# Two-layer hybrid network: gated linear, delta-rule and softmax attention, with feed-forward

A Trainium2 kernel in Tile, and a series of changes to it. Each change is traced through the code, then its result is given.

The kernel runs two blocks of two layers each on 512 tokens, held as four row blocks of 128. `take_n` and `take_t` stream weight tiles through the four-slot tags `wh` and `wl`, and `mm3` forms each product from three matmuls on high and low parts, in one of eight PSUM banks that `bank(role)` hands out as `bufs=1` tags. In `mix2`, `later(n, fn)` queues a step due after `n` ticks; `n_out` and `v_rows` call `tick()` once per k step, and at that rate one pass over the `KT` = 8 weight tiles counts as eight ticks, so the delta-rule inversion and scan are interleaved with projections. After `settle()` empties the queue, a loop over 24 units pipelines `scores`, `weigh`, `values` and `delta_out`. Tile derives the waits for conflicting accesses from the order in which the code writes reads and writes, and `manual_schedule` keeps PE in that order inside its region.

## The inputs

The reference program's inputs, by name, type and shape:

~~~text
x: float32 [1, 512, 1024]
p: float32 [2, 1, 512, 256]
positions: int32 [1, 512]
ln_mix: float32 [2, 1024]
w_in: float32 [2, 1024, 2784]
mla_q_norm: float32 [2, 384]
w_uq: float32 [2, 384, 768]
mla_kv_norm: float32 [2, 256]
w_ukv: float32 [2, 256, 1024]
gla_w_gate_fwd: float32 [2, 16, 256]
gla_b_gate_fwd: float32 [2, 256]
gla_w_gate_bwd: float32 [2, 16, 256]
gla_b_gate_bwd: float32 [2, 256]
gla_out_norm: float32 [2, 128]
w_out: float32 [2, 1024, 1024]
ple_norm: float32 [2, 1024]
w_ple_gate: float32 [2, 1024, 1024]
w_ple_proj: float32 [2, 256, 1024]
final_norm: float32 [1024]
w_in_2: float32 [2, 1024, 3592]
dn_conv_w_2: float32 [2, 4, 1536]
dn_a_log_2: float32 [2, 4]
dn_dt_bias_2: float32 [2, 4]
dn_norm_w_2: float32 [2, 128]
w_out_2: float32 [2, 1024, 1024]
ffn_w_in_2: float32 [2, 1024, 5632]
ffn_conv_w_2: float32 [2, 3, 5632]
ffn_conv_b_2: float32 [2, 5632]
ffn_w_out_2: float32 [2, 2816, 1024]
norm_pre_mix_2: float32 [2, 1024]
norm_post_mix_2: float32 [2, 1024]
norm_pre_ffn_2: float32 [2, 1024]
norm_post_ffn_2: float32 [2, 1024]
~~~

## The kernel

This version passes the check below. Parts that the changes do not touch are left out, as marked.

~~~python
from contextlib import ExitStack
import numpy as np
import concourse.bass as bass
import concourse.tile as tile
from concourse import mybir
F32 = mybir.dt.float32
F32R = mybir.dt.float32r
I32 = mybir.dt.int32
AF = mybir.ActivationFunctionType
ALU = mybir.AluOpType
AX = mybir.AxisListType
PSUM = bass.MemoryType.PSUM
DRAM = bass.MemoryType.DRAM
P = 128
SEQ = 512
NT = SEQ // P
D = 1024
KT = D // P
EPS = 1e-6
LAYERS = 2
D_FF = 2816
NPAIR = D_FF // P
NEG = -1e30
WR, WH, NRT = 2, 4, 4
# ... lines 25 to 29 left out
W_TOTAL = LAYERS * sum(W1_SIZES)
# ... lines 31 to 75 left out
N_GAIN = 13
# ... lines 77 to 80 left out
def body(ctx, tc, a, out, plan, n1=LAYERS, n2=LAYERS, dbg=None):
# ... lines 82 to 84 left out
    def pool(name, stack, bufs=1, **kw):
        return stack.enter_context(tc.tile_pool(name=name, bufs=bufs, reuse_waits="tile", **kw))
# ... lines 87 to 93 left out
    dr = ctx.enter_context(tc.tile_pool(name="dr", bufs=2, space=DRAM))
    psum = ctx.enter_context(tc.tile_pool(name="psum", bufs=1, space=PSUM))
    banks, turn = {}, {}
    def deal(**roles):
        banks.clear()
        banks.update(roles)
    def bank(role):
        b = banks[role]
        i = turn[role] = (turn.get(role, -1) + 1) % len(b)
        return psum.tile([P, 512], F32, tag=f"b{b[i]}", name=f"ps_{role}")
    deal(mm=(0, 1, 2, 3), tr=(4, 5, 6, 7))
    ident = base.tile([P, P], F32, name="ident")
    powm = base.tile([P, 4], F32, name="powm")
    nc.gpsimd.memset(powm, -0.5)
    ones = base.tile([P, 4], F32, name="ones")
# ... lines 109 to 111 left out
    def take(n, pick):
# ... lines 113 to 115 left out
        with tc.high_priority(offset=lead[0]):
            raw = wraw.tile([P, 1024], F32, tag="wr", name="wr", bufs=WR)
            nc.sync.dma_start(raw[:, :n], a["w"][o:o + P * n].rearrange("(p n) -> p n", p=P))
            hi = wts.tile([P, 1024], F32R, tag="wh", name="wh", bufs=WH)
            lo = wts.tile([P, 1024], F32R, tag="wl", name="wl", bufs=WH)
# ... lines 121 to 123 left out
    def take_n(name, l, cols, kts):
        c = len(cols)
        g = max(1, 1024 // c)
        res = []
        for i in range(0, len(kts), g):
            ks = kts[i:i + g]
            def pick(I, ks=ks):
                w = I[name][l][:, cols]
                return np.concatenate([w[k * P:(k + 1) * P] for k in ks], 1)
            hi, lo = take(c * len(ks), pick)
            for j in range(len(ks)):
                res.append((hi[:, j * c:(j + 1) * c], lo[:, j * c:(j + 1) * c]))
        return res
    def take_t(name, l, colsets, kt):
        def pick(I):
            w = I[name][l]
            return np.concatenate(
                [w[k * P:(k + 1) * P][:, c] for c in colsets for k in range(kt)], 1)
# ... lines 142 to 147 left out
    def mm3(ps, l, r, start, stop):
        nc.tensor.matmul(ps, l[0], r[0], start=start, stop=False)
        nc.tensor.matmul(ps, l[0], r[1], start=False, stop=False)
        nc.tensor.matmul(ps, l[1], r[0], start=False, stop=stop)
    def cut(pair, sl):
        return pair[0][:, sl], pair[1][:, sl]
    def tsl(t, n=P):
        return slice(t * n, (t + 1) * n)
    def v4(ap):
        return ap.rearrange("p (t c) -> p t c", t=NT)
    def mid(ap, n):
        return ap.unsqueeze(1).to_broadcast([ap.shape[0], n, ap.shape[1]])
    def end(ap, n):
        return ap.unsqueeze(2).to_broadcast([P, ap.shape[1], n])
    late = []
    def flush():
        with tc.high_priority(offset=0):
            while late:
                late.pop(0)()
    steps = []
    def later(n, fn):
        steps.append([n, fn])
    def tick():
# ... lines 171 to 178 left out
    def settle():
        while steps:
            tick()
    def n_out(w, xk, c, evac, k_outer=False, then={}):
        nk = len(w)
        if k_outer:
            pss = [bank("mm") for _ in range(NT)]
            for k in range(nk):
                for t in range(NT):
                    mm3(pss[t][:, :c], cut(xk[k], tsl(t)), w[k], k == 0, k == nk - 1)
            for t in range(NT):
                evac(t, pss[t])
            return
        for t in range(NT):
            ps = bank("mm")
            for k in range(nk):
                mm3(ps[:, :c], cut(xk[k], tsl(t)), w[k], k == 0, k == nk - 1)
                tick()
            if late:
                late.pop(0)()
            evac(t, ps)
            if t in then:
                then[t]()
# ... lines 202 to 231 left out
    def split(src, hi, lo):
        nc.scalar.copy(hi, src)
        nc.vector.tensor_tensor(lo, src, hi.bitcast(F32), ALU.subtract)
    def split_scaled(src, s, hi, lo):
        nc.scalar.activation(hi, src, AF.Copy, scale=s)
        nc.vector.scalar_tensor_tensor(lo, src, s, hi.bitcast(F32), ALU.mult, ALU.subtract)
    def flip(src, n=NT, role="tr", w=P):
        ps = bank(role)
        for j in range(n):
            nc.tensor.transpose(ps[:w, tsl(j)], src[:, tsl(j, w)], ident)
        return ps
    def rstd(ss, w, inv_n, pl=sml, bufs=4):
        r = pl.tile([P, 4], F32, tag="rstd", name="rstd", bufs=bufs)
        nc.gpsimd.tensor_scalar(r[:, :w], ss, inv_n, EPS, ALU.mult, ALU.add)
        r2 = sml.tile([P, 4], F32, tag="rstd2", name="rstd2")
        nc.gpsimd.tensor_tensor(r2[:, :w], r[:, :w], powm[:, :w], ALU.pow)
        return r2
    def sumsq(src, junk):
        ss = sml.tile([P, 1], F32, tag="ss", name="ss")
        nc.scalar.activation(junk, src, AF.Square, accum_out=ss)
        return ss
    H0, H1 = slice(0, 512), slice(512, 1024)
    def rstd2(halves, junk):
        ss = sml.tile([P, 2], F32, tag="ss2", name="ss2")
        r = sml.tile([P, 2], F32, tag="r2h", name="r2h")
# ... lines 257 to 259 left out
        r2 = sml.tile([P, 1], F32, tag="r2o", name="r2o")
        nc.gpsimd.tensor_tensor(r2, r[:, 1:2], powm[:, :1], ALU.pow)
        return r2
    def load_x(pl, src):
        x = pl.tile([P, NT, D], F32, name="x")
        for t in range(NT):
            nc.sync.dma_start(x[:, t], src[:, t])
        return x
    def gain_row(pl, i):
        g = pl.tile([P, D], F32, tag="gain", name="gain", bufs=2)
        nc.sync.dma_start(g, a["gain"][i:i + 1, :].partition_broadcast(P))
        return g
    def act_tiles():
        xh = [acts.tile([P, 4, SEQ], F32R, tag="xh", name="xh", bufs=2) for _ in range(2)]
        xl = [acts.tile([P, 4, SEQ], F32R, tag="xl", name="xl", bufs=2) for _ in range(2)]
        return xh, xl
    def op_tile(i, name, dt_=F32R):
        return ops.tile([P, 4, SEQ], dt_, tag=f"op{i}", name=name, bufs=2)
    def op_tiles():
        return [op_tile(0, "x2h") for _ in range(2)], [op_tile(1, "x2l") for _ in range(2)]
    def klist(xt):
        xh, xl = xt
        return [(xh[k // 4][:, k % 4], xl[k // 4][:, k % 4]) for k in range(KT)]
    def norm_t(halves, gain, t, xt, pl=wk, bufs=2, r=None):
        xn = [pl.tile([P, 512], F32, tag="xn", name="xn", bufs=bufs) for _ in range(2)]
# ... lines 285 to 288 left out
        def flips():
            for h in range(2):
                ps = flip(xn[h])
                split(v4(ps), xt[0][h][:, :, tsl(t)], xt[1][h][:, :, tsl(t)])
        late.append(flips)
    def two(ap):
        return [ap[:, H0], ap[:, H1]]
    def tmp(n=512):
        return wk.tile([P, 512], F32, tag="th", name="th")[:, :n]
    def rope(src, cs, sn, dst):
        H = src.shape[1]
# ... lines 300 to 305 left out
    def silu2(src, dst, n):
        th = tmp(n)
        nc.scalar.activation(th, src, AF.Tanh, scale=0.5)
        nc.vector.scalar_tensor_tensor(dst, th, 1.0, src, ALU.add, ALU.mult)
    def heads(ap, h=4):
        return ap.rearrange("p (h d) -> p h d", h=h)
    def block1():
        with ExitStack() as c1:
            b1 = pool("b1", c1)
            CS = b1.tile([P, NT, 64], F32, name="CS")
            SN = b1.tile([P, NT, 64], F32, name="SN")
            cst1 = b1.tile([P, 96 + SEQ], F32, name="cst1")
            inv1, scan, diag2 = cst1[:, 0:32], cst1[:, 32:32 + SEQ], cst1[:, 32 + SEQ:96 + SEQ]
            icst1 = b1.tile([P, P], I32, name="icst1")
            amask = [b1.tile([P, NT, P], F32, name=f"amask{i}") for i in range(2)]
            xt = act_tiles()
            with ExitStack() as c0:
                p0 = pool("p0", c0)
                x = p0.tile([P, NT, D], F32, name="x")
# ... lines 325 to 327 left out
                xj = p0.tile([P, D], F32, name="xj")
                def norm0(t):
                    norm_t(two(x[:, t]), g, t, xt, p0, 2, rstd(sumsq(x[:, t], xj), 1, 1.0 / D, p0, 1)[:, 0:1])
# ... lines 331 to 343 left out
                posi = p0.tile([P, NT], I32, name="posi")
                nc.sync.dma_start(posi, a["pos"])
                posf = p0.tile([P, NT], F32, name="posf")
                nc.vector.tensor_copy(posf, posi)
                ang = p0.tile([P, NT, 32], F32, name="ang")
                kk = p0.tile([P, NT, 32], F32, name="kk")
                ki = p0.tile([P, NT, 32], I32, name="ki")
# ... lines 351 to 375 left out
    def rng1(i):
        return np.arange(o1[i], o1[i + 1])
    def first_w(l, kts=range(KT), before=()):
        return [*before, *take_n("w_in", l, np.concatenate([rng1(i) for i in (1, 2, 7, 8)]), kts)]
    def layer1(l, xt, xd, CS, SN, cst, pss):
# ... lines 381 to 383 left out
        with ExitStack() as cl:
# ... lines 385 to 387 left out
            par = pl.tile([P, 4], F32, name="par")
# ... lines 389 to 391 left out
            def gt(tag, n):
                return pc.tile([P, SEQ], F32, tag=tag, name=tag, bufs=n)
            def pair4(i, name):
                return [op_tile(i, name) for _ in range(2)]
            def pairs(hl):
                return [(hl[0][:, k], hl[1][:, k]) for k in range(4)]
            qn = pair4(0, "qn")
            cqh, cql = pair4(1, "cq")
            qr = pl.tile([P, 4, SEQ], F32R, name="qr")
            kr = [pl.tile([P, SEQ], F32R, name=f"kr{i}") for i in range(2)]
            early = pl.tile([P, 2048], F32, tag="vmh", name="early", bufs=1)
# ... lines 403 to 406 left out
            lgr = pl.tile([P, 1024], F32R, name="lgr")
# ... lines 408 to 410 left out
            gqk = pl.tile([P, 4, SEQ], F32, tag="gqk", name="gqk", bufs=1)
            gq, gk = (gqk[:, 0], gqk[:, 1]), (gqk[:, 2], gqk[:, 3])
            gv = pc.tile([P, NT, 512], F32, name="gv")
            sgg = pc.tile([P, NT, 512], F32, name="sgg")
            sga = pl.tile([P, 4, SEQ], F32, name="sga")
            F, B = slice(0, 64), slice(64, 128)
            yt = []
            nbias = pl.tile([P, 4], F32, name="nbias")
# ... lines 419 to 436 left out
            def gla_scale(h):
                b = gs[h]["b"]
                bv = b.rearrange("p (n c) -> p n c", c=64)
                ref = sml.tile([P, 3, 8], F32, tag="ref", name="ref", bufs=2)
# ... lines 441 to 446 left out
                dec = sml.tile([P, 8], F32, tag="dec", name="dec", bufs=3)
# ... lines 448 to 463 left out
            def gla_scores(h):
# ... lines 465 to 469 left out
                A = amask[h % 2]
# ... lines 471 to 478 left out
            def gla_state(h):
# ... lines 480 to 485 left out
                S = pc.tile([P, 8, P], F32, tag="S", name="S", bufs=1)
# ... lines 487 to 497 left out
            def gla_own(h):
                gs[h]["o"] = o = bank("og")
                for t in range(NT):
                    nc.tensor.matmul(o[:, tsl(t)], gs[h]["A"][:, t], gv[:, t, tsl(h)], start=t == 0, stop=False)
            def gla_past(h):
                o, qe, S = (gs[h][n] for n in ("o", "qe", "S"))
                for n in range(8):
                    nc.tensor.matmul(o[tsl(n % 2, 64), tsl(n // 2)], qe[:, tsl(n, 64)], S[:, n],
                                     start=False, stop=n >= 6)
            def gla_norm(h):
                o = gs[h]["o"]
                y = gt("y", 1)
                ss = sml.tile([P, 4], F32, tag="ss4", name="ss4")
# ... lines 511 to 516 left out
            def gla_out(h):
                ps = bank("og")
                for t in range(NT):
                    nc.tensor.transpose(ps[:, tsl(t)], sgg[:, t, tsl(h)], ident)
                split(ps, yt[0][1][:, h], yt[1][1][:, h])
            ckh = pc.tile([P, 2, SEQ], F32R, name="ckh")
            ckl = pc.tile([P, 2, SEQ], F32R, name="ckl")
            def normed(ps, n, gain):
                x = tmp(n)
                r = rstd(sumsq(ps[:, :n], x), 1, 1.0 / n)
                nc.vector.scalar_tensor_tensor(x, ps[:, :n], r[:, 0:1], gain, ALU.mult, ALU.mult)
                return x
            def ev_q(t, ps):
                x = normed(ps, 384, q_gain)
                def flips():
                    pt = flip(x, 3)
                    split(heads(pt[:, :384], 3), cqh[:, 0:3, tsl(t)], cql[:, 0:3, tsl(t)])
                late.append(flips)
            def ev_kv(t, ps):
                x = normed(ps, 256, kv_gain)
                rp = sml.tile([P, 160], F32, tag="rp", name="rp", bufs=1)
# ... lines 538 to 556 left out
            def ev_gg(t, ps):
                silu2(ps, sgg[:, t], 512)
                nc.vector.scalar_tensor_tensor(heads(sgg[:, t]), heads(sgg[:, t]), 0.5, mid(o_gain, 4),
                                               ALU.mult, ALU.mult)
            def do_gqk(j):
                for dst, i, s in ((gq, 4, 0.125), (gk, 5, 1.0)):
                    w, = take_t("w_in", l, [rng(i)[tsl(j)]], KT)
                    t_out(w, xk, lambda ps, d=dst[j], s=s: nc.scalar.activation(d, ps, AF.Copy, scale=s))
            def do_ga(h):
                w, = take_t("w_in", l, [rng(3)[tsl(h)]], KT)
                t_out(w, xk, lambda ps: silu2(ps, sga[:, h], 512))
# ... lines 568 to 571 left out
            def do_qn(hp):
                ws = take_t("w_uq", l, [nope(2 * hp), nope(2 * hp + 1)], 3)
                for i, w in enumerate(ws):
                    t_out(w, cq, lambda ps, h=2 * hp + i: split_scaled(ps, qs, qn[0][:, h], qn[1][:, h]))
# ... lines 576 to 590 left out
            def do_vm():
                vm.append(pl.tile([P, NT, 512], F32R, tag="vmh", name="vmh", bufs=1))
                vm.append(pl.tile([P, NT, 512], F32R, tag="gqk", name="vml", bufs=1))
# ... lines 594 to 636 left out
            def scores(h, hf):
                es = []
                for i in range(2):
# ... lines 640 to 644 left out
                    mx = sml.tile([P, 1], F32, tag="mx", name="mx")
                    nc.vector.tensor_reduce(mx, s, AX.X, ALU.max, negate=True)
                    e = pa.tile([P, 512], F32, tag="e", name="e", bufs=EB)
                    ls = sml.tile([P, 1], F32, tag="ls", name="ls")
# ... lines 649 to 653 left out
            def weigh(es):
                ph = pa.tile([P, NT, 256], F32R, tag="ph", name="ph", bufs=PB)
                pl_ = pa.tile([P, NT, 256], F32R, tag="pl", name="pl", bufs=PB)
                for b in range(2):
                    ps = bank("pt")
                    for j in range(2):
                        for i in range(2):
                            nc.tensor.transpose(ps[:, tsl(2 * j + i)], es[i][:, tsl(2 * b + j)], ident)
                    split(heads(ps, 2), ph[:, 2 * b:2 * b + 2], pl_[:, 2 * b:2 * b + 2])
                return ph, pl_
            def values(h, hf, pp):
# ... lines 665 to 668 left out
                y = pa.tile([P, 256], F32, tag="y", name="y", bufs=2)
# ... lines 670 to 683 left out
        with ExitStack() as co:
# ... lines 685 to 701 left out
            pj = [po.tile([P, NT, 512], F32, name=f"pj{c}") for c in range(2)]
# ... lines 703 to 709 left out
            xn = dr.tile([P, NT, D], F32, tag="xd", name="xd")
            for c in range(2):
                w = take_n("w_ple_gate", l, np.arange(c * 512, c * 512 + 512), range(KT))
                def ev(t, ps, c=c):
# ... lines 714 to 718 left out
                    if c == 1:
                        with tc.high_priority(offset=150):
                            if last:
                                xn_ = [po.tile([P, 512], F32, tag="xn", name="xn", bufs=4) for _ in range(2)]
# ... lines 723 to 732 left out
    def rng2(i):
        return np.arange(o2[i], o2[i + 1])
    def z_w(l, j):
        two_ = [rng2(i)[2 * j:2 * j + 2] for i in (7, 8)]
        return take_n("w_in_2", l, np.concatenate([rng2(6)[j * 256:j * 256 + 256], *two_]), range(KT))
    def block2(xt, xd, pss):
        with ExitStack() as c2:
            b2 = pool("b2", c2)
            def rt():
                return b2.tile([P, SEQ], F32, tag="rt", name="rt", bufs=NRT)
            par = []
            row = []
            for l in range(LAYERS):
                p_ = b2.tile([P, PAR2], F32, name=f"par2_{l}")
                nc.sync.dma_start(p_, a["par2"][l])
                par.append(p_)
                r_ = b2.tile([P, ROW2], F32, name=f"row2_{l}")
                nc.sync.dma_start(r_, a["row2"][l:l + 1, :].partition_broadcast(P))
                row.append(r_)
            dA = [dr.tile([P, 4, 256], F32, name=f"dA{l}", bufs=1) for l in range(LAYERS)]
            dT = [[dr.tile([P, 4, 256], F32, name=f"dT{l}{i}", bufs=1) for i in range(2)] for l in range(LAYERS)]
            zt = tmp()
            nc.gpsimd.memset(zt, 0.0)
            for l in range(n2):
                for d in dT[l]:
# ... lines 758 to 763 left out
    def mix2(l, rt, xt, par, row, dA, dT, pss):
        lead[0] = 50
        xk = klist(xt)
        rng, o_ = rng2, o2
        with ExitStack() as cm:
            pm = pool(f"pm{l}", cm)
            deal(mm=(0, 1, 2), tr=(3,), d=(4, 5, 6, 7), pv=(4,), qv=(5,), dS=(6, 7), po=(3,),
                 s=(0, 1, 4), pt=(2, 5), o=(3,), mo=(6, 7))
            cst2 = pm.tile([P, CONSTS["cst2"].shape[1]], F32, name="cst2")
            nc.sync.dma_start(cst2, a["cst2"])
            def cc(n):
                return cst2[:, CST2[n][0]:CST2[n][0] + CST2[n][1]]
            def gt(tag, n):
                return pm.tile([P, SEQ], F32, tag=tag, name=tag, bufs=n)
            def dt():
                return gt("dt", 8)
            def s16(nm):
                return pm.tile([P, 4, NT], F32, name=nm)
            def f16(ap):
                return ap.rearrange("p h t -> p (h t)")
            F, B = slice(0, 64), slice(64, 128)
            HF = (F, B)
            def b64(ap):
                return ap.rearrange("p (n c) -> p n c", c=64)
            d_gain, a_log, dt_b = row[:, 0:128], row[:, 128:132], row[:, 132:136]
            half_w = pm.tile([P, 48], F32, name="half_w")
# ... lines 790 to 793 left out
            for j in range(2):
                def ev(t, ps, j=j):
                    zs, th = z[t][:, tsl(j, 256)], tmp(256)
                    hs = slice(2 * j, 2 * j + 2)
                    silu2(ps[:, :256], th if j else zs, 256)
# ... lines 799 to 824 left out
            ea = pm.tile([P, 4], F32, name="ea")
            nc.scalar.activation(ea, a_log, AF.Exp)
            nc.vector.tensor_scalar(ea, ea, -1.0, None, ALU.mult)
            nc.vector.tensor_tensor(graw, sp, end(ea, NT), ALU.mult)
            ngraw = s16("ngraw")
            nc.vector.tensor_scalar(ngraw, graw, -1.0, None, ALU.mult)
            decl = pm.tile([P, 4, NT, 2], F32, name="decl")
            kd, eg = s16("kd"), s16("eg")
            def decays():
                ps = bank("d")
                nc.tensor.matmul(ps[:, 0:16], cc("tri"), f16(graw), start=True, stop=True)
                nc.tensor.matmul(ps[:, 16:32], cc("same"), f16(graw), start=True, stop=True)
                pd = ps[:, 32:64].rearrange("p (h t u) -> p h t u", h=4, u=2)
                for u in range(2):
                    for g in range(2):
                        hs = slice(2 * g, 2 * g + 2)
                        nc.tensor.matmul(pd[:, hs, :, u ^ g], cc("same")[:, 64 * u:64 * u + 1].to_broadcast([P, P]),
                                         graw[:, hs], start=True, stop=True)
                nc.vector.tensor_copy(f16(eg), ps[:, 0:16])
                nc.vector.tensor_tensor(f16(kd), ps[:, 16:32], f16(eg), ALU.subtract)
                nc.scalar.activation(kd, kd, AF.Exp)
                nc.scalar.activation(eg, eg, AF.Exp)
                nc.scalar.activation(decl, pd, AF.Exp)
            later(16, decays)
            ordered = cm.enter_context(ExitStack())
            ordered.enter_context(tc.manual_schedule(engines={mybir.EngineType.PE}))
            def conv_silu(m, ps, dst):
                with tc.high_priority(offset=0):
                    conv_silu_(m, ps, dst)
            def chunks(ap):
                return ap.rearrange("p (t u c) -> p t u c", t=NT, u=2)
            def conv_silu_(m, ps, dst):
                acc = gt("cv", 5)
                nc.scalar.activation(acc, ps, AF.Copy, scale=half_w[:, 4 * m + 3:4 * m + 4])
                for j in range(1, 4):
                    nc.vector.scalar_tensor_tensor(acc[:, j:], ps[:, :SEQ - j], half_w[:, 4 * m + 3 - j:4 * m + 4 - j],
                                                   acc[:, j:], ALU.mult, ALU.add)
                th = tmp()
                nc.scalar.activation(th, acc, AF.Tanh)
                if m % 4 < 2:
                    nc.vector.scalar_tensor_tensor(dst, th, 1.0, acc, ALU.add, ALU.mult)
                else:
                    for u in range(2):
                        nc.vector.scalar_tensor_tensor(chunks(dst)[:, :, 1 - u], chunks(th)[:, :, u], 1.0,
                                                       chunks(acc)[:, :, u], ALU.add, ALU.mult)
            def dn(m, dst):
                w, = take_t("w_in_2", l, [o_[3] + np.arange(m * P, m * P + P)], KT)
                t_out(w, xk, lambda ps: conv_silu(m, ps, dst))
            low = {"A": 0, "qT": 0, "ET": 1, "kN": 1}
            def set4(tag, dt_=F32):
                if tag in low:
                    return op_tile(low[tag], tag, dt_)
                return pm.tile([P, 4, SEQ], dt_, tag=tag, name=tag, bufs=1)
            def rows(ap):
                return [ap[:, i] for i in range(4)]
# ... lines 880 to 882 left out
            EA = set4("lo")
            E, A = EA[:, 0:2], EA[:, 2:4]
# ... lines 885 to 896 left out
            def k_heads():
                for h in range(4):
                    dn(4 + h, kT[h])
                    later(10, lambda h=h: k_rows(h))
                    if h % 2:
                        later(2 if h == 1 else 1, lambda g=h // 2: log_decays(g))
                        later(11, lambda g=h // 2: k_scores(g))
            tri = cc("tri")
            dk = [None, None]
            def log_decays(g):
                M = bank("d")
# ... lines 908 to 918 left out
            def k_scores(g):
                G, d = bank("d"), dk[g]
                for i in range(8):
                    for p in HF:
                        kc = chunks(kT[2 * g + i // NT])[:, i % NT, HF.index(p)]
                        nc.tensor.matmul(G[p, tsl(i, 64)], kc, kc, start=True, stop=True)
                nc.vector.tensor_tensor(d, d, G, ALU.mult)
                nc.vector.tensor_tensor(b64(A[:, g]), b64(d), end(f16(sa[:, 2 * g:2 * g + 2]), 64), ALU.mult)
                nc.sync.dma_start(dA[:, 2 * g:2 * g + 2], A[:, g].rearrange("p (h c) -> p h c", h=2))
                if g:
                    invert()
            def diag(d, u):
                row_ = 4 * 256
                return bass.AP(d.tensor, d.offset + 16 * (u * row_ + u % 4), [[64, 16], [row_, 16], [1, 16]])
            def invert():
                LR = dt().rearrange("p (b r c) -> p b r c", b=2, r=16)
                Lb, Rb = LR[:, 0], LR[:, 1]
                for u in range(8):
                    nc.sync.dma_start(Lb[16 * u:16 * u + 16], diag(dA, u))
                nc.sync.dma_start(Rb, a["eye16"])
                tmpb = tmp(256).rearrange("p (r c) -> p r c", r=16)
                for j in range(15):
                    n = 15 - j
                    tv = tmpb[:, :n, :j + 1]
                    nc.gpsimd.tensor_tensor(tv, Lb[:, j + 1:, j:j + 1].to_broadcast([P, n, j + 1]),
                                            Rb[:, j:j + 1, :j + 1].to_broadcast([P, n, j + 1]), ALU.mult)
                    nc.gpsimd.tensor_tensor(Rb[:, j + 1:, :j + 1], Rb[:, j + 1:, :j + 1], tv, ALU.subtract)
                nc.gpsimd.tensor_copy(Lb, Rb.rearrange("p r c -> p c r"))
                for d, b in zip(dT, (Rb, Lb)):
                    for u in range(8):
                        nc.sync.dma_start(diag(d, u), b[16 * u:16 * u + 16])
                merge_start()
            def q_rows(h):
                ps = bank("d")[:, :256]
                for t in range(NT):
                    for u, p in enumerate(HF):
                        nc.tensor.matmul(ps[p, tsl(t, 64)], chunks(kT[h])[:, t, u], chunks(qT[h])[:, t, u],
                                         start=True, stop=True)
                for u, p in enumerate(HF):
                    nc.vector.tensor_tensor(chunks(ET_[p, h])[:, :, u], b64(ps[p]), b64(E[p, h // 2, tsl(h % 2, 256)]),
                                            ALU.mult)
                sq, ps = tmp(), flip(qT[h], role="d")
                for t in range(NT):
                    nc.scalar.activation(sq[:, tsl(t)], ps[:, tsl(t)], AF.Square, accum_out=ssq[:, h, t:t + 1])
                rq = rstd(ssq[:, h], 4, 1.0)
                nc.vector.tensor_scalar(cq[:, h], rq[:, :4], float(P ** -0.5), None, ALU.mult)
                nc.vector.tensor_tensor(cq2[:, h], cq[:, h], cq[:, h], ALU.mult)
            vs = rows(set4("vs"))
            aqT = pm.tile([P, 4, SEQ], F32, name="aqT")
            akT = pm.tile([P, 4, SEQ], F32, name="akT")
            av = pm.tile([P, NT, SEQ], F32, name="av")
            cs2 = gt("cs", 1)
            nc.sync.dma_start(cs2, a["rope"])
            cos, sin = v4(cs2[:, 0:256]), v4(cs2[:, 256:512])
            w_v = []
            def ev_a(dst, s):
                def ev(t, ps):
                    r = gt("cv", 5)
                    rope(heads(ps, 8), cos[:, t], sin[:, t], heads(r, 8))
                    def turned():
                        nc.scalar.activation(dst[:, :, tsl(t)], v4(flip(r)), AF.Copy, scale=s)
                        if dst is akT and t == NT - 1:
                            operands()
                    later(7, turned)
                return ev
            def v_rows(t, role="mm"):
                ps = bank(role)
                for k in range(KT):
                    mm3(ps, cut(xk[k], tsl(t)), w_v[k], k == 0, k == KT - 1)
                    tick()
                nc.scalar.copy(av[:, t], ps)
            def halves(f):
                ps = bank("d"), bank("d")
                for i in range(8):
                    for p, b in zip(HF, ps):
                        f(i, p, b)
                return tuple(zip(HF, ps))
            uN = []
            def merge_start():
                for g in range(2):
                    merge(g, 34 + 2 * g)
            def merge(g, wait):
                T, TT = dt(), dt()
                for x, d in ((T, dT[0]), (TT, dT[1])):
                    nc.sync.dma_start(x.rearrange("p (h c) -> p h c", h=2), d[:, 2 * g:2 * g + 2])
                X, Tk = dt(), dt()
                As = Tk, A[:, g]
                for A_, m in zip(As, ("m16", "m32")):
                    nc.gpsimd.tensor_tensor(b64(A_), b64(A[:, g]), mid(cc(m), 8), ALU.mult)
                def left(A_):
                    for p, ps in halves(lambda i, p, b: nc.tensor.matmul(
                            b[p, tsl(i, 64)], A_[p, tsl(i, 64)], TT[p, tsl(i, 64)], start=True, stop=True)):
                        nc.scalar.copy(X[p], ps[p])
                def right():
                    for p, ps in halves(lambda i, p, b: nc.tensor.matmul(
                            b[p, tsl(i, 64)], T[p, tsl(i, 64)], X[p, tsl(i, 64)], start=True, stop=True)):
                        nc.vector.tensor_tensor(TT[p], TT[p], ps[p], ALU.subtract)
                def turn():
                    for j in range(2):
                        ps = bank("d")
                        for t in range(NT):
                            nc.tensor.transpose(ps[F, tsl(t)], TT[:, tsl(NT * j + t, 64)], ident)
                        for u, p in enumerate(HF):
                            nc.scalar.copy(b64(T[p, tsl(j, 256)]), chunks(ps[F])[:, :, u])
                def last():
                    right()
                    nc.vector.tensor_tensor(b64(Tk), b64(TT), end(f16(sk[:, 2 * g:2 * g + 2]), 64), ALU.mult)
                def values_():
                    if not g:
                        uN.append(pm.tile([P, NT, SEQ], F32, tag="kT", name="uN", bufs=1))
                    for j in range(2):
                        h = 2 * g + j
                        ps = bank("d"), bank("d")
                        for t in range(NT):
                            for p, b in zip(HF, ps):
                                nc.tensor.matmul(b[p, tsl(t)], TT[p, tsl(NT * j + t, 64)], vs[h][p, tsl(t)],
                                                 start=True, stop=True)
                        for p, b in zip(HF, ps):
                            nc.scalar.copy(uN[0][p, :, tsl(h)], v4(b[p]))
                    if g:
                        later(3, scan_start)
                def keys():
                    for u, (p, ps) in enumerate(halves(lambda i, p, b: nc.tensor.matmul(
                            b[:, tsl(i, 64)], kN[2 * g + i // NT][p, tsl(i % NT)], Tk[p, tsl(i, 64)],
                            start=True, stop=True))):
                        for j in range(2):
                            nc.scalar.activation(chunks(wT_[:, 2 * g + j])[:, :, u], b64(ps[:, tsl(j, 256)]), AF.Copy,
                                                 scale=-1.0)
                    for h in (2 * g, 2 * g + 1):
                        nc.vector.tensor_tensor(v4(kN[h]), v4(kN[h]), end(kd[:, h], P), ALU.mult)
                for i, fn in enumerate((lambda: left(As[0]), right, turn, lambda: left(As[1]), last, keys)):
                    later(wait + 4 * i, fn)
                later(wait + 35, values_)
            order = [(g, 2 * g + j) for j in range(2) for g in range(2)]
            Ss, vns, qvs = [], [], []
            def state():
                Ss.append(pm.tile([P, 4, P], F32, tag="S", name="S", bufs=3))
                return Ss[-1]
            def scan_start():
                nc.gpsimd.memset(state(), 0.0)
                chunk(0)
            def chunk(n):
                t, u = n // 2, n % 2
                if u == 0:
                    vns.append(gt("vn", 3))
                    qvs.append(bank("qv"))
                vn, qv, pv, S = vns[t], qvs[t], bank("pv"), Ss[n]
                for g, h in order:
                    nc.tensor.matmul(pv[HF[u ^ g], tsl(h)], chunks(wT_[:, h])[:, t, u ^ g], S[:, h], start=True, stop=True)
                for g in range(2):
                    p, c = HF[u ^ g], tsl(g, 256)
                    nc.vector.tensor_tensor(vn[p, c], uN[0][p, t, c], pv[p, c], ALU.add)
                for g, h in order:
                    nc.tensor.matmul(qv[HF[u ^ g], tsl(h)], chunks(qT[h])[:, t, u ^ g], S[:, h], start=True, stop=True)
                if n < 7:
                    nc.gpsimd.tensor_tensor(state(), S, end(decl[:, :, t, u], P), ALU.mult)
                    later(2, lambda: update(n))
                else:
                    later(4, lambda: delta_norm(NT - 1))
                if u:
                    nc.vector.tensor_tensor(v4(uN[0][:, t]), v4(qv), end(eg[:, :, t], P), ALU.mult)
            def update(n):
# ... lines 1081 to 1089 left out
                if u == 0 and t:
                    delta_norm(t - 1)
                later(3, lambda: chunk(n + 1))
            def delta_norm(t):
                oN = uN[0][:, t]
                po = bank("po")
                for h in range(4):
                    nc.tensor.matmul(po[:, tsl(h)], ET_[:, h, tsl(t)], vns[t][:, tsl(h)], start=True, stop=True)
                nc.vector.tensor_tensor(oN, oN, po, ALU.add)
                sq = dt()
                nc.scalar.activation(sq, oN, AF.Square)
                ss = sml.tile([P, 4], F32, tag="ss4", name="ss4")
                nc.vector.tensor_reduce(ss, v4(sq), AX.X, ALU.add)
                nc.vector.tensor_tensor(ss, ss, cq2[:, :, t], ALU.mult)
                r = rstd(ss, 4, 1.0 / P)
                r2 = sml.tile([P, 4], F32, tag="r2", name="r2")
                nc.vector.tensor_tensor(r2, r[:, :4], cq[:, :, t], ALU.mult)
                nc.vector.tensor_tensor(v4(oN), v4(oN), end(r2, P), ALU.mult)
                nc.vector.tensor_tensor(oN, oN, z[t], ALU.mult)
                if t == NT - 1:
                    operands()
            def delta_out(t):
                ps = flip(uN[0][:, t], role="mo")
                yh, yl = yt[0][1][:, :, tsl(t)], yt[1][1][:, :, tsl(t)]
                split(v4(ps)[:, 0:2], yh[:, 0:2], yl[:, 0:2])
                for i, o in (HF, HF[::-1]):
                    split(v4(ps)[:, 2:4, i], yh[:, 2:4, o], yl[:, 2:4, o])
            qs, ks = [], []
            ready = []
            def operands():
                ready.append(1)
                if len(ready) < 2:
                    return
                qs.extend([set4("A", F32R), set4("qT", F32R)])
                ks.extend([(set4("kN", F32R), set4("vs", F32R)), (set4("ET", F32R), set4("lo", F32R))])
                for own, oth, qx, (kx, lx) in ((F, B, qs[0], ks[0]), (B, F, qs[1], ks[1])):
                    nc.scalar.copy(kx[own], akT[own])
                    nc.sync.dma_start(kx[oth].bitcast(F32), kx[own].bitcast(F32))
                    nc.vector.tensor_tensor(lx[own], akT[own], kx[own].bitcast(F32), ALU.subtract)
                    nc.sync.dma_start(lx[oth].bitcast(F32), lx[own].bitcast(F32))
                    nc.scalar.copy(qx[own], aqT[own])
                    nc.vector.tensor_tensor(qx[oth], aqT[own], qx[own].bitcast(F32), ALU.subtract)
            yt = []
            k_heads()
            for h in range(4):
                vT = gt("cv", 5)
                dn(8 + h, vT)
                later(14, lambda h=h, vT=vT: nc.vector.tensor_tensor(v4(vs[h]), v4(flip(vT)), end(sv[:, h], P), ALU.mult))
            for h in range(4):
                dn(h, qT[h])
                later(15, lambda h=h: q_rows(h))
            lead[0] = 30
            n_out(take_n("w_in_2", l, rng(0), range(KT)), xk, 512, ev_a(aqT, 0.125))
            n_out(take_n("w_in_2", l, rng(1), range(KT)), xk, 512, ev_a(akT, 1.0))
            w_v.extend(take_n("w_in_2", l, rng(2), range(KT)))
            for t in range(2):
                v_rows(t)
            settle()
            ordered.close()
            yt.extend(act_tiles())
            lead[0] = 5
            lnc = gt("cs", 1)
# ... lines 1152 to 1154 left out
            def scores(qt, hs):
                with tc.high_priority(offset=0):
                    return scores_(qt, hs)
            def scores_(qt, hs):
                n = (qt + 1) * P
                w = max(n, 256)
                s = bank("s")
                e = gt("dt", 8)
                for i, h in enumerate(hs):
# ... lines 1164 to 1167 left out
                    mx = sml.tile([P, 1], F32, tag="mx2", name="mx2", bufs=6)
                    sm = sml.tile([P, 1], F32, tag="sm2", name="sm2", bufs=6)
                    eh = e[:, i * n:(i + 1) * n]
                    nc.vector.tensor_tensor_reduce(out=eh, in0=s[:, i * w:i * w + n], in1=lnc[:, SEQ - n:], op0=ALU.add,
                                                   op1=ALU.min, scale=-1.0, scalar=3e38, accum_out=mx)
                    nc.scalar.activation(eh, eh, AF.Exp, scale=-1.0, bias=mx, accum_out=sm)
                    nc.vector.reciprocal(sm, sm)
                    nc.vector.tensor_scalar(eh, eh, sm, None, ALU.mult)
                return e
            def weigh(qt, hs, e):
                n = (qt + 1) * P * len(hs)
                p_ = gt("cv", 5)
                nc.scalar.copy(p_[:, :n], flip(e, n // P, role="pt")[:, :n])
                return p_
            def values(qt, pair, o):
# ... lines 1183 to 1187 left out
            def finish(qt, o):
                split(v4(o), yt[0][0][:, :, tsl(qt)], yt[1][0][:, :, tsl(qt)])
            def project(t):
                ps = bank("mo")
                for k in range(KT):
                    mm3(ps, cut(klist(yt)[k], tsl(t)), wo[k], k == 0, k == KT - 1)
                nc.scalar.copy(mix0[t], ps)
            units = []
            for qt in range(NT):
                g = 2 if qt < 2 else 1
                units += [(qt, tuple(range(h, h + g)), h + g == 8) for h in range(0, 8, g)]
            st, per, pend = {}, {}, []
            D1, D2, IW = 2, 5, 9
            IV = [2 + 2 * i for i in range(NT - 2)]
            IO = range(6, 6 + NT)
            for i in range(len(units) + D2):
                if i < len(units):
                    qt, hs, _ = units[i]
                    st[i] = scores(qt, hs)
                if 0 <= i - D1 < len(units):
                    qt, hs, _ = units[i - D1]
                    st[i - D1] = weigh(qt, hs, st[i - D1])
                if i in IV:
                    v_rows(2 + IV.index(i), "mo")
                if i == IW:
                    wo.extend(take_n("w_out_2", l, np.arange(512), range(KT)))
                if i in IO:
                    delta_out(IO.index(i))
                if i - D2 >= 0:
                    qt, hs, end_ = units[i - D2]
                    pend.extend((h, st[i - D2], j) for j, h in enumerate(hs))
                    if len(pend) == 2:
                        if qt not in per:
                            per[qt] = bank("o")
                        values(qt, pend, per[qt])
                        pend.clear()
# ... lines 1224 to 1231 left out
    PART = (14, 8)
    def ffn2(l, rt, xd, par, yk, mix0):
        with ExitStack() as cf:
            pf = pool(f"pf{l}", cf)
            deal(mm=(0, 1, 2, 3), tr=(4, 5, 6, 7))
            lead[0] = 80
            x2 = op_tiles()
            g1 = gain_row(pf, 7 + l)
            g2 = gain_row(pf, 9 + l)
            xm = dr.tile([P, NT, D], F32, tag="xm", name="xm")
            def half():
                return pf.tile([P, 512], F32, tag="mt", name="mt", bufs=8)
            def add_norm(t, m, g, src, dst):
                xs = pf.tile([P, D], F32, tag="xs", name="xs", bufs=2)
# ... lines 1246 to 1275 left out
            for part, npair in enumerate(PART):
                hid = klist(act_tiles()) if part == 0 else []
                while len(hid) < npair:
                    hid.append((pf.tile([P, SEQ], F32R, tag="hh", name="hh", bufs=8),
                                pf.tile([P, SEQ], F32R, tag="hl", name="hl", bufs=8)))
                def w_in(m):
                    return take_t("ffn_w_in_2", l, [np.arange(m * P, m * P + P)], KT)[0]
# ... lines 1283 to 1296 left out
                if part == 1:
                    g3 = gain_row(pf, 11 + l)
                    if not last:
                        xo = dr.tile([P, NT, D], F32, tag="xd", name="xd")
# ... lines 1301 to 1325 left out
GAINS = ["ln_mix", "ple_norm", "final_norm", "norm_pre_mix_2", "norm_post_mix_2", "norm_pre_ffn_2", "norm_post_ffn_2"]
# ... lines 1327 to 1348 left out
def weight_stream(plan, I):
    return np.concatenate([np.ascontiguousarray(pick(I)).reshape(-1) for _, pick in plan])
def kernel(**inputs):
    import concourse.bacc as _bacc
    from concourse.bass_utils import run_bass_kernel_spmd as _run
    I = {n: np.asarray(v) for n, v in inputs.items()}
    nc = _bacc.Bacc("TRN2", target_bir_lowering=False, num_devices=1, dynamic_dma_scratch_size=1024)
    arrays, args = {}, {}
    for name, v in host_arrays(I).items():
        arrays[f"in_{name}"] = v
        args[name] = nc.dram_tensor(f"in_{name}", v.shape, mybir.dt.from_np(v.dtype), kind="ExternalInput").ap()
    args["w"] = nc.dram_tensor("in_w", (W_TOTAL,), F32, kind="ExternalInput").ap()
    out = nc.dram_tensor("out_0", (P, NT, D), F32, kind="ExternalOutput").ap()
# ... lines 1362 to 1369 left out
~~~

## The check

Each version is built for the chip and then run in the instruction-level simulator with its race detector on. The run must end, and the outputs must be finite and agree with the reference within bounds. A version can fail by a data race (a PSUM bank conflict among them), a semaphore race, a deadlock, NaN or inf, wrong values, a read of memory that it has not written, or a refusal by the build. The simulator fills memory that was never written with NaN and refuses most reads of bytes that still belong to an earlier tile. Tile gives a tile its slot at its first write; tiles of one tag take their slots in the order in which the code first writes them, while other ready work may be reordered; a deadlock over slots is found when the kernel is built.

## Change 1, to the kernel above

~~~diff
--- before.py
+++ after.py
@@ -995,6 +995,7 @@
                 return tuple(zip(HF, ps))
             uN = []
             def merge_start():
+                uN.append(pm.tile([P, NT, SEQ], F32, tag="kT", name="uN", bufs=1))
                 for g in range(2):
                     merge(g, 34 + 2 * g)
             def merge(g, wait):
@@ -1024,8 +1025,6 @@
                     right()
                     nc.vector.tensor_tensor(b64(Tk), b64(TT), end(f16(sk[:, 2 * g:2 * g + 2]), 64), ALU.mult)
                 def values_():
-                    if not g:
-                        uN.append(pm.tile([P, NT, SEQ], F32, tag="kT", name="uN", bufs=1))
                     for j in range(2):
                         h = 2 * g + j
                         ps = bank("d"), bank("d")
@@ -1035,8 +1034,6 @@
                                                  start=True, stop=True)
                         for p, b in zip(HF, ps):
                             nc.scalar.copy(uN[0][p, :, tsl(h)], v4(b[p]))
-                    if g:
-                        later(3, scan_start)
                 def keys():
                     for u, (p, ps) in enumerate(halves(lambda i, p, b: nc.tensor.matmul(
                             b[:, tsl(i, 64)], kN[2 * g + i // NT][p, tsl(i % NT)], Tk[p, tsl(i, 64)],
@@ -1046,9 +1043,10 @@
                                                  scale=-1.0)
                     for h in (2 * g, 2 * g + 1):
                         nc.vector.tensor_tensor(v4(kN[h]), v4(kN[h]), end(kd[:, h], P), ALU.mult)
-                for i, fn in enumerate((lambda: left(As[0]), right, turn, lambda: left(As[1]), last, keys)):
+                    if g:
+                        later(3, scan_start)
+                for i, fn in enumerate((lambda: left(As[0]), right, turn, lambda: left(As[1]), last, values_, keys)):
                     later(wait + 4 * i, fn)
-                later(wait + 35, values_)
             order = [(g, 2 * g + j) for j in range(2) for g in range(2)]
             Ss, vns, qvs = [], [], []
             def state():
@@ -1132,12 +1130,12 @@
             yt = []
             k_heads()
             for h in range(4):
+                dn(h, qT[h])
+                later(17, lambda h=h: q_rows(h))
+            for h in range(4):
                 vT = gt("cv", 5)
                 dn(8 + h, vT)
                 later(14, lambda h=h, vT=vT: nc.vector.tensor_tensor(v4(vs[h]), v4(flip(vT)), end(sv[:, h], P), ALU.mult))
-            for h in range(4):
-                dn(h, qT[h])
-                later(15, lambda h=h: q_rows(h))
             lead[0] = 30
             n_out(take_n("w_in_2", l, rng(0), range(KT)), xk, 512, ev_a(aqT, 0.125))
             n_out(take_n("w_in_2", l, rng(1), range(KT)), xk, 512, ev_a(akT, 1.0))
~~~

The change allocates `uN` in `merge_start`, runs `values_` as a step between `last` and `keys`, starts the scan from `keys`, and projects the q heads before the v heads with `q_rows` delayed by 17. Two things are to be checked: whether every `q_rows` reads `kT` before `values_` first writes `uN`, and whether all four `vs[h]` are written before the `values_` that reads them.

Count ticks from the end of `k_heads()`, eight to a `dn`. The q heads end at 8, 16, 24 and 32, so `later(17, lambda h=h: q_rows(h))` puts the four `q_rows` at 25, 33, 41 and 49. `k_scores(1)` runs at 11 and leads through `invert()` to `merge_start()`. In `merge(g, 34 + 2 * g)` `values_` is now step 5, at 11 + 34 + 20 = 65 for group 0 and 67 for group 1. `uN` takes the `kT` slot at its first write, at 65, after the last `q_rows` at 49, so this place holds.

The v heads end at 40, 48, 56 and 64, and `later(14, ...)` writes `vs[0]` to `vs[3]` at 54, 62, 70 and 78. Group 0 reads `vs[0]` and `vs[1]` at 65, both written.

Group 1 reads `vs[2]` and `vs[3]` at 67, three and eleven ticks before their writers are emitted. The matmuls on `vs[h][p, tsl(t)]` have no earlier writer to wait for and read what the slot held before; a chip would compute with those bytes too.

Verdict: it reads memory that it has not written, or goes out of bounds.

Result: the version read memory that it had not written, or went out of bounds.

~~~text
RuntimeError: Attempt to read data for sbuf tensor vs_6755 (id: 985) accessed memory that's potentially conflicting with
  - pj0_5835 (line 702, 
~~~

## Change 2, to the kernel above

~~~diff
--- before.py
+++ after.py
@@ -845,7 +845,7 @@
                 nc.scalar.activation(kd, kd, AF.Exp)
                 nc.scalar.activation(eg, eg, AF.Exp)
                 nc.scalar.activation(decl, pd, AF.Exp)
-            later(16, decays)
+            later(6, decays)
             ordered = cm.enter_context(ExitStack())
             ordered.enter_context(tc.manual_schedule(engines={mybir.EngineType.PE}))
             def conv_silu(m, ps, dst):
@@ -957,7 +957,7 @@
                 for u, p in enumerate(HF):
                     nc.vector.tensor_tensor(chunks(ET_[p, h])[:, :, u], b64(ps[p]), b64(E[p, h // 2, tsl(h % 2, 256)]),
                                             ALU.mult)
-                sq, ps = tmp(), flip(qT[h], role="d")
+                sq, ps = tmp(), flip(qT[h])
                 for t in range(NT):
                     nc.scalar.activation(sq[:, tsl(t)], ps[:, tsl(t)], AF.Square, accum_out=ssq[:, h, t:t + 1])
                 rq = rstd(ssq[:, h], 4, 1.0)
@@ -995,8 +995,9 @@
                 return tuple(zip(HF, ps))
             uN = []
             def merge_start():
+                uN.append(pm.tile([P, NT, SEQ], F32, tag="kT", name="uN", bufs=1))
                 for g in range(2):
-                    merge(g, 34 + 2 * g)
+                    merge(g, 46 + 2 * g)
             def merge(g, wait):
                 T, TT = dt(), dt()
                 for x, d in ((T, dT[0]), (TT, dT[1])):
@@ -1024,8 +1025,6 @@
                     right()
                     nc.vector.tensor_tensor(b64(Tk), b64(TT), end(f16(sk[:, 2 * g:2 * g + 2]), 64), ALU.mult)
                 def values_():
-                    if not g:
-                        uN.append(pm.tile([P, NT, SEQ], F32, tag="kT", name="uN", bufs=1))
                     for j in range(2):
                         h = 2 * g + j
                         ps = bank("d"), bank("d")
@@ -1035,8 +1034,6 @@
                                                  start=True, stop=True)
                         for p, b in zip(HF, ps):
                             nc.scalar.copy(uN[0][p, :, tsl(h)], v4(b[p]))
-                    if g:
-                        later(3, scan_start)
                 def keys():
                     for u, (p, ps) in enumerate(halves(lambda i, p, b: nc.tensor.matmul(
                             b[:, tsl(i, 64)], kN[2 * g + i // NT][p, tsl(i % NT)], Tk[p, tsl(i, 64)],
@@ -1046,9 +1043,10 @@
                                                  scale=-1.0)
                     for h in (2 * g, 2 * g + 1):
                         nc.vector.tensor_tensor(v4(kN[h]), v4(kN[h]), end(kd[:, h], P), ALU.mult)
-                for i, fn in enumerate((lambda: left(As[0]), right, turn, lambda: left(As[1]), last, keys)):
+                    if g:
+                        later(3, scan_start)
+                for i, fn in enumerate((lambda: left(As[0]), right, turn, lambda: left(As[1]), last, values_, keys)):
                     later(wait + 4 * i, fn)
-                later(wait + 35, values_)
             order = [(g, 2 * g + j) for j in range(2) for g in range(2)]
             Ss, vns, qvs = [], [], []
             def state():
@@ -1109,7 +1107,7 @@
                 if t == NT - 1:
                     operands()
             def delta_out(t):
-                ps = flip(uN[0][:, t], role="mo")
+                ps = flip(uN[0][:, t], role="po")
                 yh, yl = yt[0][1][:, :, tsl(t)], yt[1][1][:, :, tsl(t)]
                 split(v4(ps)[:, 0:2], yh[:, 0:2], yl[:, 0:2])
                 for i, o in (HF, HF[::-1]):
@@ -1132,12 +1130,12 @@
             yt = []
             k_heads()
             for h in range(4):
+                dn(h, qT[h])
+                later(10, lambda h=h: q_rows(h))
+            for h in range(4):
                 vT = gt("cv", 5)
                 dn(8 + h, vT)
-                later(14, lambda h=h, vT=vT: nc.vector.tensor_tensor(v4(vs[h]), v4(flip(vT)), end(sv[:, h], P), ALU.mult))
-            for h in range(4):
-                dn(h, qT[h])
-                later(15, lambda h=h: q_rows(h))
+                later(10, lambda h=h, vT=vT: nc.vector.tensor_tensor(v4(vs[h]), v4(flip(vT)), end(sv[:, h], P), ALU.mult))
             lead[0] = 30
             n_out(take_n("w_in_2", l, rng(0), range(KT)), xk, 512, ev_a(aqT, 0.125))
             n_out(take_n("w_in_2", l, rng(1), range(KT)), xk, 512, ev_a(akT, 1.0))
@@ -1199,7 +1197,7 @@
             st, per, pend = {}, {}, []
             D1, D2, IW = 2, 5, 9
             IV = [2 + 2 * i for i in range(NT - 2)]
-            IO = range(6, 6 + NT)
+            IO = range(1, 1 + NT)
             for i in range(len(units) + D2):
                 if i < len(units):
                     qt, hs, _ = units[i]
~~~

The change reorders q and v heads, retimes `decays`, `q_rows`, `merge` and `values_`, and moves the `qT` flip to `tr` and an earlier `delta_out` to `po`. Two things are to be checked: whether every `vs[h]` is written before `values_` reads it, and whether `delta_out` is done with bank 3 before `per[qt]` opens an accumulation there.

Count ticks from the end of `k_heads()`, eight to a `dn`. The v heads end at 40, 48, 56 and 64, and `later(10, ...)` writes the four `vs[h]` at 50, 58, 66 and 74. `merge_start()` runs at 11, inside `k_scores(1)`, and `values_` is step 5 of `merge(g, 46 + 2 * g)`: 11 + 46 + 20 = 77 and 79. Both follow 74. The last `q_rows`, at 42, also precedes the first `uN` write into the `kT` slot.

`po` and `o` are both bank 3, tag `b3` with one slot. `IO = range(1, 1 + NT)` puts `delta_out` at steps 1 to 4; with `D2` = 5 `per[0]` opens at step 5, so all four tiles come first in code order.

Each is emptied by `split` into `yt`, which needs the `xh` and `xl` slots of `xt`, whose last reader is `v_rows(3)` at step 4. That call uses `mo`, banks 6 and 7, and after `ordered.close()` PE may run it ahead of a `flip` waiting for bank 3. Nothing in that chain needs `per[0]`.

Verdict: it passes the check.

Result: the version passed the check.

## Change 3, on top of change 2

~~~diff
--- before.py
+++ after.py
@@ -767,6 +767,7 @@
         rng, o_ = rng2, o2
         with ExitStack() as cm:
             pm = pool(f"pm{l}", cm)
+            cm.enter_context(tc.manual_schedule(engines={mybir.EngineType.PE}))
             deal(mm=(0, 1, 2), tr=(3,), d=(4, 5, 6, 7), pv=(4,), qv=(5,), dS=(6, 7), po=(3,),
                  s=(0, 1, 4), pt=(2, 5), o=(3,), mo=(6, 7))
             cst2 = pm.tile([P, CONSTS["cst2"].shape[1]], F32, name="cst2")
@@ -949,7 +950,10 @@
                         nc.sync.dma_start(diag(d, u), b[16 * u:16 * u + 16])
                 merge_start()
             def q_rows(h):
-                ps = bank("d")[:, :256]
+                sq, ps = tmp(), flip(qT[h])
+                for t in range(NT):
+                    nc.scalar.activation(sq[:, tsl(t)], ps[:, tsl(t)], AF.Square, accum_out=ssq[:, h, t:t + 1])
+                ps = bank("tr")[:, :256]
                 for t in range(NT):
                     for u, p in enumerate(HF):
                         nc.tensor.matmul(ps[p, tsl(t, 64)], chunks(kT[h])[:, t, u], chunks(qT[h])[:, t, u],
@@ -1107,7 +1111,7 @@
                 if t == NT - 1:
                     operands()
             def delta_out(t):
-                ps = flip(uN[0][:, t], role="po")
+                ps = flip(uN[0][:, t], role="mo")
                 yh, yl = yt[0][1][:, :, tsl(t)], yt[1][1][:, :, tsl(t)]
                 split(v4(ps)[:, 0:2], yh[:, 0:2], yl[:, 0:2])
                 for i, o in (HF, HF[::-1]):
@@ -1140,10 +1144,9 @@
             n_out(take_n("w_in_2", l, rng(0), range(KT)), xk, 512, ev_a(aqT, 0.125))
             n_out(take_n("w_in_2", l, rng(1), range(KT)), xk, 512, ev_a(akT, 1.0))
             w_v.extend(take_n("w_in_2", l, rng(2), range(KT)))
-            for t in range(2):
+            for t in range(NT):
                 v_rows(t)
             settle()
-            ordered.close()
             yt.extend(act_tiles())
             lead[0] = 5
             lnc = gt("cs", 1)
@@ -1195,9 +1198,8 @@
                 g = 2 if qt < 2 else 1
                 units += [(qt, tuple(range(h, h + g)), h + g == 8) for h in range(0, 8, g)]
             st, per, pend = {}, {}, []
-            D1, D2, IW = 2, 5, 9
-            IV = [2 + 2 * i for i in range(NT - 2)]
-            IO = range(1, 1 + NT)
+            D1, D2, IW = 3, 5, 0
+            IO = range(2, 2 + NT)
             for i in range(len(units) + D2):
                 if i < len(units):
                     qt, hs, _ = units[i]
@@ -1205,8 +1207,6 @@
                 if 0 <= i - D1 < len(units):
                     qt, hs, _ = units[i - D1]
                     st[i - D1] = weigh(qt, hs, st[i - D1])
-                if i in IV:
-                    v_rows(2 + IV.index(i), "mo")
                 if i == IW:
                     wo.extend(take_n("w_out_2", l, np.arange(512), range(KT)))
                 if i in IO:
~~~

The change keeps PE in code order throughout `mix2`, squares `qT` first in `q_rows`, runs all `v_rows` before `settle`, and retimes `weigh`, `wo` and `delta_out`. Two things are to be checked: whether no PE instruction waits for a bank or slot that only a later PE instruction frees, and whether `w_v` has had its last reader before `wo` takes its `wh` and `wl` slots.

`deal` puts `mm` on banks 0 to 2, which `n_out` and `v_rows` hold open across ticks; the steps run inside them use roles on banks 3 to 7. Only `qvs` keeps a bank from step to step: bank 5, from an even `chunk` to the odd one. Role `d` also deals bank 5, but its last user is `keys` of group 1, which itself queues `scan_start`; `q_rows` is now on `tr`. In the loop `s` (0, 1, 4), `pt` (2, 5), `mo` (6, 7) and `o` (3) are disjoint, and only `per[qt]` is held over steps. With `D1` = 3, step 14 has the `p_` of units 8 to 11 live, four of five `cv` slots. No PE instruction needs a later one.

`w_v` is 8 / 2 = 4 takes and fills all `WH` = 4 slots of `wh` and `wl`. All four `v_rows` stand before `settle()` and the loop has none, so `wo` at step 0 follows the last reader. Those reads are also the last of `xt`, which frees the `xh` and `xl` slots for `yt`.

Verdict: it passes the check.

Result: the version passed the check.

## Change 4, on top of change 3

~~~diff
--- before.py
+++ after.py
@@ -847,8 +847,6 @@
                 nc.scalar.activation(eg, eg, AF.Exp)
                 nc.scalar.activation(decl, pd, AF.Exp)
             later(6, decays)
-            ordered = cm.enter_context(ExitStack())
-            ordered.enter_context(tc.manual_schedule(engines={mybir.EngineType.PE}))
             def conv_silu(m, ps, dst):
                 with tc.high_priority(offset=0):
                     conv_silu_(m, ps, dst)
@@ -941,10 +939,10 @@
                 for j in range(15):
                     n = 15 - j
                     tv = tmpb[:, :n, :j + 1]
-                    nc.gpsimd.tensor_tensor(tv, Lb[:, j + 1:, j:j + 1].to_broadcast([P, n, j + 1]),
+                    nc.vector.tensor_tensor(tv, Lb[:, j + 1:, j:j + 1].to_broadcast([P, n, j + 1]),
                                             Rb[:, j:j + 1, :j + 1].to_broadcast([P, n, j + 1]), ALU.mult)
-                    nc.gpsimd.tensor_tensor(Rb[:, j + 1:, :j + 1], Rb[:, j + 1:, :j + 1], tv, ALU.subtract)
-                nc.gpsimd.tensor_copy(Lb, Rb.rearrange("p r c -> p c r"))
+                    nc.vector.tensor_tensor(Rb[:, j + 1:, :j + 1], Rb[:, j + 1:, :j + 1], tv, ALU.subtract)
+                nc.vector.tensor_copy(Lb, Rb.rearrange("p r c -> p c r"))
                 for d, b in zip(dT, (Rb, Lb)):
                     for u in range(8):
                         nc.sync.dma_start(diag(d, u), b[16 * u:16 * u + 16])
@@ -961,9 +959,6 @@
                 for u, p in enumerate(HF):
                     nc.vector.tensor_tensor(chunks(ET_[p, h])[:, :, u], b64(ps[p]), b64(E[p, h // 2, tsl(h % 2, 256)]),
                                             ALU.mult)
-                sq, ps = tmp(), flip(qT[h])
-                for t in range(NT):
-                    nc.scalar.activation(sq[:, tsl(t)], ps[:, tsl(t)], AF.Square, accum_out=ssq[:, h, t:t + 1])
                 rq = rstd(ssq[:, h], 4, 1.0)
                 nc.vector.tensor_scalar(cq[:, h], rq[:, :4], float(P ** -0.5), None, ALU.mult)
                 nc.vector.tensor_tensor(cq2[:, h], cq[:, h], cq[:, h], ALU.mult)
@@ -1038,6 +1033,8 @@
                                                  start=True, stop=True)
                         for p, b in zip(HF, ps):
                             nc.scalar.copy(uN[0][p, :, tsl(h)], v4(b[p]))
+                    if g:
+                        later(3, scan_start)
                 def keys():
                     for u, (p, ps) in enumerate(halves(lambda i, p, b: nc.tensor.matmul(
                             b[:, tsl(i, 64)], kN[2 * g + i // NT][p, tsl(i % NT)], Tk[p, tsl(i, 64)],
@@ -1047,10 +1044,9 @@
                                                  scale=-1.0)
                     for h in (2 * g, 2 * g + 1):
                         nc.vector.tensor_tensor(v4(kN[h]), v4(kN[h]), end(kd[:, h], P), ALU.mult)
-                    if g:
-                        later(3, scan_start)
-                for i, fn in enumerate((lambda: left(As[0]), right, turn, lambda: left(As[1]), last, values_, keys)):
+                for i, fn in enumerate((lambda: left(As[0]), right, turn, lambda: left(As[1]), last, keys)):
                     later(wait + 4 * i, fn)
+                later(wait + 35, values_)
             order = [(g, 2 * g + j) for j in range(2) for g in range(2)]
             Ss, vns, qvs = [], [], []
             def state():
@@ -1111,7 +1107,7 @@
                 if t == NT - 1:
                     operands()
             def delta_out(t):
-                ps = flip(uN[0][:, t], role="mo")
+                ps = flip(uN[0][:, t], role="po")
                 yh, yl = yt[0][1][:, :, tsl(t)], yt[1][1][:, :, tsl(t)]
                 split(v4(ps)[:, 0:2], yh[:, 0:2], yl[:, 0:2])
                 for i, o in (HF, HF[::-1]):
~~~

The change drops the inner `manual_schedule` and second `qT` flip, moves the `invert` recurrence to the vector engine, delays `values_` to `wait + 35` with `scan_start` behind it, and puts `delta_out` on `po`. Two things are to be checked: whether `wT_` and `uN` are complete for both groups before `chunk(0)` reads them, and whether `delta_out` is done with bank 3 before `per[qt]` opens there.

Counted from `merge_start`, `merge(g, 46 + 2 * g)` puts `last` at 62 and 64, `keys` at 66 and 68, and `values_` at `wait + 35`, 81 and 83. `keys` writes the `wT_` columns of its two heads; `values_` writes the `uN[0]` columns of its two, from the `TT` that `last` finished. `vs[3]` is written at 8 * 8 + 10 = 74 ticks after `k_heads()`, which is 63 here. `later(3, scan_start)` stands in `values_` under `if g`, so the last of the four writers queues the scan, for 86, and `chunk(0)` finds both tensors complete. That `values_` is also the last user of role `d`, before `qvs` holds bank 5.

`delta_out` on `po` and `per[qt]` on `o` share tag `b3`. `IO` is steps 2 to 5, and `per[0]` opens at step 5 below `if i in IO`, so all four `delta_out` tiles come first; the `manual_schedule` at the start of `mix2` keeps PE in that order. Their `split` calls write `yt`, whose slots `xt` gave up with the last `v_rows` before `settle()`, so bank 3 empties without later PE work.

Verdict: it passes the check.

Result: the version passed the check.

## Change 5, to the kernel above

~~~diff
--- before.py
+++ after.py
@@ -1132,20 +1132,19 @@
             yt = []
             k_heads()
             for h in range(4):
+                dn(h, qT[h])
+                later(10, lambda h=h: q_rows(h))
+            for h in range(4):
                 vT = gt("cv", 5)
                 dn(8 + h, vT)
-                later(14, lambda h=h, vT=vT: nc.vector.tensor_tensor(v4(vs[h]), v4(flip(vT)), end(sv[:, h], P), ALU.mult))
-            for h in range(4):
-                dn(h, qT[h])
-                later(15, lambda h=h: q_rows(h))
+                later(10, lambda h=h, vT=vT: nc.vector.tensor_tensor(v4(vs[h]), v4(flip(vT)), end(sv[:, h], P), ALU.mult))
             lead[0] = 30
             n_out(take_n("w_in_2", l, rng(0), range(KT)), xk, 512, ev_a(aqT, 0.125))
             n_out(take_n("w_in_2", l, rng(1), range(KT)), xk, 512, ev_a(akT, 1.0))
             w_v.extend(take_n("w_in_2", l, rng(2), range(KT)))
-            for t in range(2):
+            for t in range(NT):
                 v_rows(t)
             settle()
-            ordered.close()
             yt.extend(act_tiles())
             lead[0] = 5
             lnc = gt("cs", 1)
~~~

The change projects the q heads before the v heads with delays of 10, runs `v_rows` for all `NT` blocks before `settle`, and leaves `ordered` open until `cm` exits. Two things are to be checked: whether every `vs[h]` is written before `values_` reads it, and whether PE in code order through the attention loop never waits for a slot that only a later PE instruction frees.

Count ticks from the end of `k_heads()`, eight to a `dn`. The v heads end at 40, 48, 56 and 64, and `later(10, ...)` writes the four `vs[h]` at 50, 58, 66 and 74. `merge_start()` runs at 11, and `values_` is still at `wait + 35`: 11 + 34 + 35 = 80, and 82 for group 1. Every row is written by then, and the last `q_rows`, at 42, has read `kT` before `uN` takes its slot.

In the loop `s` (0, 1, 4), `pt` (2, 5), `mo` (6, 7) and `o` (3) share no bank, and only `per[qt]` is held over steps. `v_rows(2)` and `v_rows(3)` run again at steps 2 and 4; `delta_out(0)`, the first to write `yt` into the slots of `xt`, is at step 6, and `wo` takes the slots of `w_v` at step 9.

A `p_` is written at unit + 2 and read at unit + 5, or + 6 for the first of two one-head units. At step 14 units 8 to 12 fill exactly five `cv` slots, and `values` then frees two. Three of eight `dt` slots hold `e`. Each slot is freed by earlier PE work.

Verdict: it passes the check.

Result: the version passed the check.

## Change 6, on top of change 5

~~~diff
--- before.py
+++ after.py
@@ -767,6 +767,7 @@
         rng, o_ = rng2, o2
         with ExitStack() as cm:
             pm = pool(f"pm{l}", cm)
+            cm.enter_context(tc.manual_schedule(engines={mybir.EngineType.PE}))
             deal(mm=(0, 1, 2), tr=(3,), d=(4, 5, 6, 7), pv=(4,), qv=(5,), dS=(6, 7), po=(3,),
                  s=(0, 1, 4), pt=(2, 5), o=(3,), mo=(6, 7))
             cst2 = pm.tile([P, CONSTS["cst2"].shape[1]], F32, name="cst2")
@@ -1035,8 +1036,6 @@
                                                  start=True, stop=True)
                         for p, b in zip(HF, ps):
                             nc.scalar.copy(uN[0][p, :, tsl(h)], v4(b[p]))
-                    if g:
-                        later(3, scan_start)
                 def keys():
                     for u, (p, ps) in enumerate(halves(lambda i, p, b: nc.tensor.matmul(
                             b[:, tsl(i, 64)], kN[2 * g + i // NT][p, tsl(i % NT)], Tk[p, tsl(i, 64)],
@@ -1046,9 +1045,10 @@
                                                  scale=-1.0)
                     for h in (2 * g, 2 * g + 1):
                         nc.vector.tensor_tensor(v4(kN[h]), v4(kN[h]), end(kd[:, h], P), ALU.mult)
-                for i, fn in enumerate((lambda: left(As[0]), right, turn, lambda: left(As[1]), last, keys)):
+                    if g:
+                        later(3, scan_start)
+                for i, fn in enumerate((lambda: left(As[0]), right, turn, lambda: left(As[1]), last, values_, keys)):
                     later(wait + 4 * i, fn)
-                later(wait + 35, values_)
             order = [(g, 2 * g + j) for j in range(2) for g in range(2)]
             Ss, vns, qvs = [], [], []
             def state():
~~~

The change enters a PE `manual_schedule` at the start of `mix2`, moves `values_` from `wait + 35` to the step between `last` and `keys`, and starts the scan from `keys`. Two things are to be checked: whether the longer fixed PE order leaves no instruction waiting for a later one, and whether all of `vs` that each `values_` reads is written by its new step.

The new `manual_schedule` extends the fixed PE order over the start of `mix2`, ahead of `ordered`. The projections in `mix2` that run steps inside them hold `mm`, banks 0 to 2, while those steps use roles on banks 3 to 7. `qvs` holds bank 5 between chunks, but role `d`, which also deals bank 5, is last used by `keys` of group 1, and that step queues `scan_start`. No PE instruction waits for a later one here.

Count ticks from the end of `k_heads()`, eight to a `dn`. The q heads take 32; the v heads end at 40, 48, 56 and 64, and `later(10, ...)` writes `vs[0]` to `vs[3]` at 50, 58, 66 and 74. `merge_start()` runs at 11. `values_` is now step 5 of `merge(g, 34 + 2 * g)`: 11 + 34 + 20 = 65 for group 0 and 67 for group 1.

Group 0 needs `vs[0]` and `vs[1]`, written at 50 and 58. Group 1 needs `vs[2]`, written at 66, and `vs[3]`, whose writer comes at 74, seven ticks late. Its matmuls on `vs[3]` read bytes of an earlier tile, and a chip would use them as values.

Verdict: it reads memory that it has not written, or goes out of bounds.

Result: the version read memory that it had not written, or went out of bounds.

~~~text
RuntimeError: Attempt to read data for sbuf tensor vs_6757 (id: 985) accessed memory that's potentially conflicting with
  - pj0_5835 (line 702, 
~~~
